# Folding the first layer norm's affine into the MoE modulation, and moving the residual seed of the MoE accumulators from the scalar engine to the vector engine

A Trainium2 kernel in raw Bass, reviewed for correctness before it was run.

## The reference

~~~python
import jax
import jax.numpy as jnp
from jax import lax
import numpy as np
D_MODEL = 1024
BATCH = 1
SEQ = 256
DEPTH = 2
D_MIX = D_MODEL
MLSTM_HEADS = 4
MLSTM_DQK = D_MODEL // 8
MLSTM_DV = D_MODEL // 8
MLSTM_WIDTH = MLSTM_HEADS * MLSTM_DV
CONV_WIDTH = D_MIX - MLSTM_WIDTH
CONV_K = 3
CHUNK = 64
N_GROUPS = 4
EXPERTS_PER_GROUP = 4
TOP_K = 2
D_EXPERT = D_MODEL // 2
ALPHA = (2 * DEPTH) ** 0.25
BETA = (8 * DEPTH) ** -0.25
LN_EPS = 1e-5
IN_SIZES = (MLSTM_HEADS * MLSTM_DQK, MLSTM_HEADS * MLSTM_DQK, MLSTM_WIDTH, MLSTM_WIDTH,
            MLSTM_HEADS, MLSTM_HEADS, CONV_WIDTH, CONV_WIDTH, CONV_WIDTH)
D_IN = sum(IN_SIZES)
kernel_name = 'hybrid_mlstm_shortconv_hiermoe_deepnorm_adaln'
def layer_norm(x, g, b):
    xf = x.astype(jnp.float32)
    mu = xf.mean(-1, keepdims=True)
    var = jnp.square(xf - mu).mean(-1, keepdims=True)
    y = (xf - mu) * lax.rsqrt(var + LN_EPS) * g.astype(jnp.float32) + b.astype(jnp.float32)
    return y.astype(x.dtype)
def head_norm(h, w):
    bsz, seq, nh, dv = h.shape
    mu = h.mean(-1, keepdims=True)
    var = jnp.square(h - mu).mean(-1, keepdims=True)
    hn = (h - mu) * lax.rsqrt(var + LN_EPS)
    return hn.reshape(bsz, seq, nh * dv) * w.astype(jnp.float32)
def mlstm_chunkwise(q, k, v, i_pre, f_pre):
    f32 = jnp.float32
    bsz, seq, nh, dk = q.shape
    dv = v.shape[-1]
    nc = seq // CHUNK
    def to_chunks(t):
        t = t.astype(f32).reshape((bsz, nc, CHUNK, nh) + t.shape[3:])
        return jnp.moveaxis(t, 3, 1)
    qc = to_chunks(q) * (dk ** -0.5)
    kc = to_chunks(k)
    vc = to_chunks(v)
    ig = to_chunks(i_pre)
    logf = jax.nn.log_sigmoid(to_chunks(f_pre))
    bcum = jnp.cumsum(logf, axis=-1)
    gtot = bcum[..., -1]
    causal = jnp.tril(jnp.ones((CHUNK, CHUNK), dtype=bool))
    dmat = jnp.where(causal, bcum[..., :, None] - bcum[..., None, :] + ig[..., None, :], -jnp.inf)
    a = gtot[..., None] - bcum + ig
    m_loc = a.max(-1)
    w_loc = jnp.exp(a - m_loc[..., None])
    c_loc = jnp.einsum('bhcsv,bhcsk->bhcvk', w_loc[..., None] * vc, kc)
    n_loc = jnp.einsum('bhcs,bhcsk->bhck', w_loc, kc)
    def step(carry, xs):
        c_st, n_st, m_st = carry
        g_c, m_c, cl, nl = xs
        m_new = jnp.maximum(g_c + m_st, m_c)
        decay = jnp.exp(g_c + m_st - m_new)
        inj = jnp.exp(m_c - m_new)
        c_new = decay[..., None, None] * c_st + inj[..., None, None] * cl
        n_new = decay[..., None] * n_st + inj[..., None] * nl
        return (c_new, n_new, m_new), (c_st, n_st, m_st)
    init = (jnp.zeros((bsz, nh, dv, dk), f32), jnp.zeros((bsz, nh, dk), f32),
            jnp.zeros((bsz, nh), f32))
    xs = (jnp.moveaxis(gtot, 2, 0), jnp.moveaxis(m_loc, 2, 0),
          jnp.moveaxis(c_loc, 2, 0), jnp.moveaxis(n_loc, 2, 0))
    _, (c_prev, n_prev, m_prev) = lax.scan(step, init, xs)
    c_prev = jnp.moveaxis(c_prev, 0, 2)
    n_prev = jnp.moveaxis(n_prev, 0, 2)
    m_prev = jnp.moveaxis(m_prev, 0, 2)
    e_inter = bcum + m_prev[..., None]
    m_t = jnp.maximum(e_inter, dmat.max(-1))
    s_mat = jnp.einsum('bhctk,bhcsk->bhcts', qc, kc) * jnp.exp(dmat - m_t[..., None])
    w_inter = jnp.exp(e_inter - m_t)
    num = (jnp.einsum('bhcts,bhcsv->bhctv', s_mat, vc)
           + w_inter[..., None] * jnp.einsum('bhcvk,bhctk->bhctv', c_prev, qc))
    den = s_mat.sum(-1) + w_inter * jnp.einsum('bhck,bhctk->bhct', n_prev, qc)
    h = num / jnp.maximum(jnp.abs(den), jnp.exp(-m_t))[..., None]
    return jnp.moveaxis(h, 1, 3).reshape(bsz, seq, nh, dv)
def short_gated_conv(b_gate, c_gate, h_in, w_conv):
    z = c_gate * h_in
    zc = lax.conv_general_dilated(z, w_conv[:, None, :], window_strides=(1,),
                                  padding=[(CONV_K - 1, 0)],
                                  dimension_numbers=('NWC', 'WIO', 'NWC'),
                                  feature_group_count=z.shape[-1])
    return b_gate * zc
def hier_moe(u, w_grp, b_grp, w_router, b_router, w_gate, w_up, w_down):
    f32 = jnp.float32
    bsz, seq, dm = u.shape
    t = u.reshape(bsz * seq, dm)
    grp_logits = (t @ w_grp + b_grp).astype(f32)
    grp_prob = jax.nn.softmax(grp_logits, axis=-1)
    grp_idx = jnp.argmax(grp_logits, axis=-1)
    grp_w = jnp.take_along_axis(grp_prob, grp_idx[:, None], axis=-1)
    exp_logits = (t @ w_router + b_router).astype(f32).reshape(-1, N_GROUPS, EXPERTS_PER_GROUP)
    sel_logits = jnp.take_along_axis(exp_logits, grp_idx[:, None, None], axis=1)[:, 0]
    top_vals, top_idx = lax.top_k(sel_logits, TOP_K)
    top_w = jax.nn.softmax(top_vals, axis=-1) * grp_w
    exp_w = jnp.einsum('tk,tke->te', top_w, jax.nn.one_hot(top_idx, EXPERTS_PER_GROUP, dtype=f32))
    comb = (jax.nn.one_hot(grp_idx, N_GROUPS, dtype=f32)[:, :, None] * exp_w[:, None, :]).astype(u.dtype)
    y = jnp.zeros_like(t)
    for gi in range(N_GROUPS):
        hg = (jax.nn.silu(jnp.einsum('td,edf->tef', t, w_gate[gi]))
              * jnp.einsum('td,edf->tef', t, w_up[gi]))
        y = y + jnp.einsum('tef,efd->td', hg * comb[:, gi, :, None], w_down[gi])
    return y.reshape(bsz, seq, dm)
def setup_inputs(seed: int = 0) -> dict:
    key = jax.random.key(seed)
    ks = jax.random.split(key, 24)
    nrm = jax.random.normal
    H = MLSTM_HEADS
    G, E, F = N_GROUPS, EXPERTS_PER_GROUP, D_EXPERT
    x = nrm(ks[0], (BATCH, SEQ, D_MODEL), jnp.float32)
    c = nrm(ks[1], (BATCH, D_MODEL), jnp.float32)
    w_ada = nrm(ks[2], (DEPTH, D_MODEL, 6 * D_MODEL)) * (0.2 * D_MODEL ** -0.5)
    b_ada = 0.02 * nrm(ks[3], (DEPTH, 6 * D_MODEL))
    w_in = nrm(ks[4], (DEPTH, D_MODEL, D_IN)) * D_MODEL ** -0.5
    b_i = 0.1 * nrm(ks[5], (DEPTH, H))
    b_f = jnp.linspace(3.0, 6.0, H)[None, :] + 0.1 * nrm(ks[6], (DEPTH, H))
    b_gates = jnp.concatenate([b_i, b_f], axis=-1)
    mh_norm_w = 1.0 + 0.02 * nrm(ks[7], (DEPTH, MLSTM_WIDTH))
    w_conv = nrm(ks[8], (DEPTH, CONV_K, CONV_WIDTH)) * CONV_K ** -0.5
    w_out = nrm(ks[9], (DEPTH, D_MIX, D_MODEL)) * (BETA * D_MIX ** -0.5)
    ln1_g = 1.0 + 0.02 * nrm(ks[10], (DEPTH, D_MODEL))
    ln1_b = 0.02 * nrm(ks[11], (DEPTH, D_MODEL))
    w_grp = nrm(ks[12], (DEPTH, D_MODEL, G)) * D_MODEL ** -0.5
    b_grp = 0.01 * nrm(ks[13], (DEPTH, G))
    w_router = nrm(ks[14], (DEPTH, D_MODEL, G * E)) * D_MODEL ** -0.5
    b_router = 0.01 * nrm(ks[15], (DEPTH, G * E))
    w_gate = nrm(ks[16], (DEPTH, G, E, D_MODEL, F)) * D_MODEL ** -0.5
    w_up = nrm(ks[17], (DEPTH, G, E, D_MODEL, F)) * D_MODEL ** -0.5
    w_down = nrm(ks[18], (DEPTH, G, E, F, D_MODEL)) * (BETA * F ** -0.5)
    ln2_g = 1.0 + 0.02 * nrm(ks[19], (DEPTH, D_MODEL))
    ln2_b = 0.02 * nrm(ks[20], (DEPTH, D_MODEL))
    return {'x': x, 'c': c, 'w_ada': w_ada, 'b_ada': b_ada, 'w_in': w_in, 'b_gates': b_gates,
            'mh_norm_w': mh_norm_w, 'w_conv': w_conv, 'w_out': w_out, 'ln1_g': ln1_g,
            'ln1_b': ln1_b, 'w_grp': w_grp, 'b_grp': b_grp, 'w_router': w_router,
            'b_router': b_router, 'w_gate': w_gate, 'w_up': w_up, 'w_down': w_down,
            'ln2_g': ln2_g, 'ln2_b': ln2_b}
def reference(x, c, w_ada, b_ada, w_in, b_gates, mh_norm_w, w_conv, w_out, ln1_g, ln1_b,
              w_grp, b_grp, w_router, b_router, w_gate, w_up, w_down, ln2_g, ln2_b):
    bsz, seq, _ = x.shape
    H = MLSTM_HEADS
    split_at = np.cumsum(IN_SIZES)[:-1].tolist()
    cond = jax.nn.silu(c)
    for l in range(DEPTH):
        mod = cond @ w_ada[l] + b_ada[l]
        sh1, sc1, gt1, sh2, sc2, gt2 = [m[:, None, :] for m in jnp.split(mod, 6, axis=-1)]
        u = x * (1 + sc1) + sh1
        proj = u @ w_in[l]
        q, k, v, o, i_pre, f_pre, cb, cc, ch = jnp.split(proj, split_at, axis=-1)
        i_pre = i_pre + b_gates[l, :H]
        f_pre = f_pre + b_gates[l, H:]
        h = mlstm_chunkwise(q.reshape(bsz, seq, H, MLSTM_DQK), k.reshape(bsz, seq, H, MLSTM_DQK),
                            v.reshape(bsz, seq, H, MLSTM_DV), i_pre, f_pre)
        h = head_norm(h, mh_norm_w[l]) * jax.nn.sigmoid(o.astype(jnp.float32))
        y_conv = short_gated_conv(cb, cc, ch, w_conv[l])
        mix = jnp.concatenate([h.astype(x.dtype), y_conv], axis=-1) @ w_out[l]
        x = layer_norm(ALPHA * x + (1 + gt1) * mix, ln1_g[l], ln1_b[l])
        u = x * (1 + sc2) + sh2
        y = hier_moe(u, w_grp[l], b_grp[l], w_router[l], b_router[l], w_gate[l], w_up[l], w_down[l])
        x = layer_norm(ALPHA * x + (1 + gt2) * y, ln2_g[l], ln2_b[l])
    return x
_drawn_inputs = setup_inputs
def setup_inputs(seed=0):
    import zlib
    import numpy as np
    out = dict(_drawn_inputs(seed))
    spreads = {}
    factors = {'mh_norm_w': 8.0, 'b_grp': 23.018, 'b_router': 20.486}
    for name, (base, spread) in spreads.items():
        noise = np.random.default_rng([zlib.crc32(name.encode()), seed]).standard_normal(out[name].shape)
        drawn = base * np.exp(spread * noise) if base else spread * noise
        out[name] = jnp.asarray(drawn.astype(out[name].dtype))
    for name, factor in factors.items():
        out[name] = (out[name] * factor).astype(out[name].dtype)
    return out
~~~

## The kernel before

This version passed the check below.

Parts that the change does not touch are left out, as marked.

~~~python
from collections import deque
from contextlib import ExitStack
import concourse.bass as bass
from concourse import mybir
ACT = mybir.ActivationFunctionType
ALU = mybir.AluOpType
AX = mybir.AxisListType
F32 = mybir.dt.float32
BF16 = mybir.dt.bfloat16
I32 = mybir.dt.int32
P = 128
HEADS = 4
EPS = 1e-5
CAP = 64
MASKED = -1e30
def trunk_kernel(nc, x, c, w_ada, b_ada, w_in, b_gates, mh_norm_w, w_conv, w_out, ln1_g, ln1_b,
                 w_grp, b_grp, w_router, b_router, w_gate, w_up, w_down, ln2_g, ln2_b, out):
    _, SEQ, D = x.shape
    DEPTH = w_in.shape[0]
    G, E, _, F = w_gate.shape[1:]
    T = SEQ // P
    KC = D // P
    FC = F // P
    DK = D // 8
    WM = HEADS * DK
    CH = WM // P
    EXPERTS = G * E
    PAIRS = EXPERTS // 2
    ROUNDS = SEQ // CAP
    NMOD = 6 * D // P
    ALPHA = float((2 * DEPTH) ** 0.25)
    SCALE = float(DK) ** -0.5
    assert DEPTH == 2 and T == 2 and DK == P and WM == 512 and 2 * CAP == P and CH == HEADS and F == 512
    RING = 6
    COLS = 512
    STREAM = [[("ada", 0, i) for i in range(4)], []]
# ... lines 37 to 42 left out
    PLACE = {}
    MOE = []
# ... lines 45 to 49 left out
    UNIT_AT = {n: unit for unit, n in PLACE.items()}
    SLOT, BEFORE, USE = [], [], []
# ... lines 52 to 60 left out
    NBLK = 24
    COL_GATES = 4 * WM
    PROJ_COL = [0, WM, 2 * WM, 3 * WM, COL_GATES + 8 + WM, COL_GATES + 8 + 2 * WM, COL_GATES + 8]
    ADA_COL = [COLS * i for i in (0, 1, 2, 3, 6, 7, 4, 5, 8, 9, 10, 11)]
    GATE1, GATE2 = 6, 10
    WEIGHED = range(4, 12)
    ctx = ExitStack()
    with ctx:
        def sb(name, shape, dt=F32):
            return ctx.enter_context(nc.sbuf_tensor(name, shape, dt))
        def sem(name):
            return ctx.enter_context(nc.semaphore(name))
        bank = [ctx.enter_context(nc.psum_tensor(f"bank{i}", [P, COLS], F32)) for i in range(8)]
# ... lines 74 to 83 left out
        last_rank = sb("last_rank", [P, G])
        ones = sb("ones", [P, P])
        partials = sb("partials", [P, P])
        fold = sb("fold", [P, G + EXPERTS])
        pick_i = sb("pick_i", [8, HEADS])
        pick_f = sb("pick_f", [8, HEADS])
        pick_negf = sb("pick_negf", [8, HEADS])
        head_row = sb("head_row", [HEADS, HEADS, P])
        slots = sb("slots", [P, CAP])
        zeros = sb("zeros", [P, COLS], BF16)
        b_gates_col = sb("b_gates_col", [8, DEPTH])
        b_route_row = sb("b_route_row", [P, DEPTH, G + EXPERTS])
        b_ada_col = sb("b_ada_col", [P, DEPTH, NMOD])
        w_conv_col = sb("w_conv_col", [P, DEPTH, 3 * CH])
        cond = sb("cond", [P, KC, 32])
        mh_w = sb("mh_w", [P, WM])
        ln_g = sb("ln_g", [P, D])
        ln_b = sb("ln_b", [P, D])
        gate_row = sb("gate_row", [P, D])
        acc = bench[:, 0:GATE2 - 4, :]
        mod = sb("mod", [P, 4, KC])
        part = bench[:, GATE2 - 4:KC, :]
        X = sb("X", [P, T, D])
        uT = sb("uT", [P, KC, SEQ])
        qT = sb("qT", [P, HEADS, SEQ])
# ... lines 109 to 111 left out
        ccT = sb("ccT", [P, CH, SEQ])
        zT = sb("zT", [P, CH, 2 + SEQ])
        gate2 = zT[:, :, 2:2 + SEQ]
        convT = sb("convT", [P, SEQ])
        mixT = sb("mixT", [P, KC, SEQ])
        gate_pre, gate_neg, gate_ln = mixT[0:8, 0, :], mixT[0:8, 1, :], mixT[0:8, 2, :]
        a_row, neg_g, neg_m = mixT[0:HEADS, 3, :], mixT[0:HEADS, 4, :], mixT[0:HEADS, 5, :]
        hb = sb("hb", [P, T, WM])
        expo = sb("expo", [P, HEADS, 3 * P])
        b_ada_rows = expo[0:NMOD, 0, 0:DEPTH * P].rearrange("r (l p) -> r l p", l=DEPTH)
        w_conv_rows = expo[0:3 * CH, 1, 0:DEPTH * P].rearrange("r (l p) -> r l p", l=DEPTH)
        c_rows = expo[0:KC, 2, 0:P]
        b_moe_rows = hb[0:4, :, :]
        cums = [sb(f"cums{i}", [8, P + SEQ]) for i in range(2)]
        maxs = [sb(f"maxs{i}", [HEADS, P + SEQ]) for i in range(2)]
        a_col = sb("a_col", [P, T, HEADS])
        exp_neg_m = sb("exp_neg_m", [P, T, HEADS])
        den = sb("den", [P, T, HEADS])
        dmax = sb("dmax", [P, T, HEADS])
        stats_h = sb("stats_h", [P, T * HEADS, 6])
        mv_h = sb("mv_h", [P, T * HEADS, 2])
        stats = sb("stats", [P, T, 4, 6])
        mv = sb("mv", [P, T, 2])
        var = sb("var", [P, 8])
        lnv = sb("lnv", [P, 8])
# ... lines 137 to 277 left out
        def expert_dma(eng, l, p, j, s, signal):
# ... lines 279 to 282 left out
            dst = ring[s][:, :, :].rearrange("p (e r) n -> p e (r n)", e=rows)
            eng.dma_start(dst, src).then_inc(signal, 16)
        def out_pieces(t, half):
            if t == 0 or half == 0:
# ... lines 287 to 290 left out
        def rows_of(c):
            o = c // 2 % 2 * COLS + c // 4 * SEQ
            return slice(o + c % 2, o + SEQ, 2)
        def load_gates(eng, l):
            eng.dma_start(b_gates_col[:, l:l + 1], b_gates[l].rearrange("(k a) -> k a", a=1)).then_inc(small_landed[l], 16)
            eng.dma_start(w_gates_sb[:, l, :, :], w_in[l].rearrange("(k p) n -> p k n", p=P)[:, :, COL_GATES:COL_GATES + 8]).then_inc(small_landed[l], 16)
        block = ctx.enter_context(nc.Block())
        @block.sync
        def _(sp):
            sp.dma_start(c_rows, c.rearrange("a (k p) -> (a k) p", p=P)).then_inc(c_landed, 16)
            for n in range(2):
                sp.dma_start(ring[n][:, :, :], unit_source(("ada", 0, n))).then_inc(landed[n], 16)
            for l in range(DEPTH):
                sp.dma_start(b_ada_rows[:, l, :], b_ada[l].rearrange("(k p) -> k p", p=P)).then_inc(cols_landed, 16)
                sp.dma_start(w_conv_rows[:, l, :], w_conv[l].rearrange("k (c p) -> (k c) p", p=P)).then_inc(cols_landed, 16)
                sp.dma_start(b_moe_rows[:, l, :], b_ada[l, 3 * D:5 * D].rearrange("(r n) -> r n", n=COLS)).then_inc(cols_landed, 16)
            for l in range(DEPTH):
                for unit in STREAM[l]:
                    n = PLACE[unit]
                    if n < 2:
                        continue
                    if unit == ("proj", 0, 0):
                        for t in range(T):
                            sp.dma_start(X[:, t, :], x[0, t * P:(t + 1) * P, :]).then_inc(x_landed, 16)
                    if BEFORE[n] is not None:
                        released(sp, BEFORE[n])
                    sp.dma_start(ring[SLOT[n]][:, :, :], unit_source(unit)).then_inc(landed[SLOT[n]], 16)
                for p in range(PAIRS):
                    for j in range(6):
                        n = MOE[l] + 6 * p + j
                        if BEFORE[n] is None:
                            sp.wait_ge(row_ext, 4 * l + 4)
                        else:
                            released(sp, BEFORE[n])
                        expert_dma(sp, l, p, j, SLOT[n], landed[SLOT[n]])
                sp.wait_ge(flag_ready, l + 1)
                more = sp.value_load(flag[0:1, l:l + 1])
                with sp.If(more != 0):
                    sp.wait_ge(main.down, 3 * PAIRS * (l + 1))
                    with sp.Fori(0, ROUNDS - 1) as r:
                        with sp.Fori(0, PAIRS) as p:
                            for j in range(6):
                                sp.wait_ge(over[l].down, 3 * (r * PAIRS + p))
                                expert_dma(sp, l, p, j, j, over_landed[l][j])
                    sp.wait_ge(over[l].down, 3 * (ROUNDS - 1) * PAIRS)
            sp.wait_ge(x_ready, 2 * T * (DEPTH - 1) + T + 1)
            sp.dma_start(out[0, 0:P, :], X[:, 0, :]).then_inc(stored, 16)
            for cols, done in in_halves:
                sp.wait_ge(done, 2 * DEPTH if done is half_ready else 2 * T * DEPTH)
                sp.dma_start(out[0, P:SEQ, cols], X[:, 1, cols]).then_inc(stored, 16)
            sp.wait_ge(stored, 16 * 3)
        @block.gpsimd
        def _(pool):
# ... lines 344 to 346 left out
            def load_gate_row(l, which):
                gt = (2, 5)[which]
                pool.dma_start(gate_row[:, :], b_ada[l, gt * D:(gt + 1) * D].partition_broadcast(P)).then_inc(gate_landed, 16)
            def load_head_weight(l):
                pool.dma_start(mh_w[:, :], mh_norm_w[l].partition_broadcast(P)).then_inc(head_landed, 16)
            def load_norm_rows(l, which):
                g, b = ((ln1_g, ln1_b), (ln2_g, ln2_b))[which]
                pool.dma_start(ln_g[:, :], g[l].partition_broadcast(P)).then_inc(rows_landed, 16)
                pool.dma_start(ln_b[:, :], b[l].partition_broadcast(P)).then_inc(rows_landed, 16)
            def load_route(i):
                pool.dma_start(b_route_row[:, i, 0:G], b_grp[i].partition_broadcast(P)).then_inc(route_landed, 16)
                pool.dma_start(b_route_row[:, i, G:G + EXPERTS], b_router[i].partition_broadcast(P)).then_inc(route_landed, 16)
                for c in range(0, KC, 2):
                    o = rows_of(c).start
                    for w, n0, n1 in ((w_grp, 0, G), (w_router, G, G + EXPERTS)):
                        pool.dma_start(w_route_sb[:, i, c:c + 2, n0:n1],
                                       w[i, o:o + SEQ, :].rearrange("(p j) n -> p j n", j=2)).then_inc(route_landed, 16)
            pool.memset(ident[:, :], 0.0).then_inc(const_step, 1)
            pool.memset(partials[:, :], 0.0).then_inc(const_step, 1)
            pool.memset(causal[:, :], 0.0).then_inc(const_step, 1)
# ... lines 367 to 374 left out
            pool.wait_ge(const_step, 9)
            select(ident[:, :], [[-1, P]], 0, 1, ALU.not_equal, 1.0).then_inc(const_step, 1)
            for r in range(4):
                pool.wait_ge(const_step, 10 + r)
# ... lines 379 to 392 left out
            pool.wait_ge(const_step, 23)
            pool.memset(tmp[:, 0:1], 0.0).then_inc(consts, 1)
            pool.memset(fold[:, :], 0.0).then_inc(const_step, 1)
            for r in range(4):
                pool.wait_ge(const_step, 24 + r)
                select(fold[:, :], [[-1, G + EXPERTS]], -32 * r, 1, ALU.not_equal, 1.0).then_inc(const_step, 1)
            for l in range(DEPTH):
                if l:
                    pool.wait_ge(x_ready, 2 * T * l)
                arrived(pool, "proj", l, 4 if l == 0 else 1)
                load_gate_row(l, 0)
                load_head_weight(l)
                if l == 0:
                    arrived(pool, "wout", l, 1)
                load_norm_rows(l, 0)
                if l == 0:
                    for i in range(DEPTH):
                        load_route(i)
                    for i in range(1, DEPTH):
                        load_gates(pool, i)
                pool.wait_ge(x_ready, 2 * T * l + T)
                load_gate_row(l, 1)
                load_norm_rows(l, 1)
        @block.tensor
        def _(pe):
            def stay_busy(n, bk=7):
                for _ in range(n):
                    pe.matmul(bank[bk][:, :], zeros[:, 0:P], zeros[:, :], start=True, stop=True)
            def ada_unit(i):
                if i >= 2:
                    pe.wait_ge(ada_part, i - 1)
                arrived(pe, "ada", 0, i)
                w = ring[slot(("ada", 0, i))]
                for kc in range(KC):
                    g = kc % 4
                    last = pe.matmul(bank[4 + i % 2][32 * g:32 * g + 32, :], cond[:, kc, :], w[:, kc, :],
                                     start=(kc < 4), stop=(kc >= 4), tile_position=(0, 32 * g))
                last.then_inc(ada_sum, 1)
            def columns(bk, i, rows, sums, done):
                for q in range(4):
                    cols, to = slice(q * P, (q + 1) * P), 4 * i + q
# ... lines 434 to 436 left out
                    last = pe.matmul(bank[bk][:, to:to + 1], sums[:, cols], rows[:, 0:1], start=True, stop=True)
                last.then_inc(done, 1)
            def gate_row_half(l, i):
                pe.wait_ge(weighed, turn(l, i))
                pe.matmul(bank[4 + i % 2][:, :], ones[:, :], weighed_sums(l, i), start=True, stop=True).then_inc(row_ext, 1)
            def four_sums(bk, l, units, done):
                for g, i in enumerate(units):
                    last = pe.matmul(bank[bk][32 * g:32 * g + 32, :], ones[:, 0:32], weighed_sums(l, i),
                                     start=True, stop=True, tile_position=(0, 32 * g))
                last.then_inc(done, 1)
            def four_columns(bk, sums, pieces, done):
                for q, cols in enumerate(pieces):
                    last = pe.transpose(bank[bk][:, q * P:(q + 1) * P], sums[:, cols], ident[:, :])
                last.then_inc(done, 1)
            def small_columns():
                pe.wait_ge(cols_landed, 16 * 3 * DEPTH)
                for i in range(DEPTH):
                    pe.transpose(bank[7][:, 64 * i:64 * i + NMOD], b_ada_rows[:, i, :], ident[0:NMOD, 0:NMOD])
                    for k in range(4):
                        pe.transpose(bank[7][:, 192 + 16 * i + 4 * k:196 + 16 * i + 4 * k],
                                     b_moe_rows[:, i, k // 2 * SEQ + k % 2:(k // 2 + 1) * SEQ:2], ident[0:4, 0:4])
                    last = pe.transpose(bank[7][:, 128 + 16 * i:128 + 16 * i + 3 * CH], w_conv_rows[:, i, :],
                                        ident[0:3 * CH, 0:3 * CH])
                last.then_inc(cols_ready, 1)
            def ada_units():
                for i in range(4):
                    ada_unit(i)
                    if i == 1:
                        small_columns()
                    stay_busy(3, 3)
                    pe.wait_ge(ada_part, i + 1)
                    columns(6, i, partials, part[:, i % 2, :], in_ext)
                    if i < 3:
# ... lines 470 to 483 left out
            def clear_quarters(bk):
                pe.matmul(bank[bk][:, 0:SEQ], zeros[:, 0:P], zeros[:, 0:SEQ], start=True, stop=False, skip_group_check=True)
            def in_quarters(bk, weights, done, tokens=slice(0, SEQ)):
                n = weights.shape[2]
                for kc in range(KC):
                    g = kc % 4
                    last = pe.matmul(bank[bk][32 * g:32 * g + n, tokens], weights[:, kc, :], uT[:, kc, tokens], start=False,
                                     stop=(kc >= 4), tile_position=(0, 32 * g), skip_group_check=True)
                last.then_inc(done, 1)
            def proj_block(l, u, b0, q):
                w = ring[slot(("proj", l, u))]
# ... lines 495 to 512 left out
            def gather(S, n, b):
# ... lines 514 to 517 left out
                for kc in range(KC):
# ... lines 519 to 524 left out
                    if kc % 4 == 3:
                        last.then_inc(S.gath, 1)
            def gate_up(bk, b, s, here, done):
                for h in range(2):
                    here(h)
                    for k in range(4):
                        for j in range(2):
                            last = pe.matmul(bank[bk][CAP * j:CAP * (j + 1), :], xg[b][:, 4 * h + k, CAP * j:CAP * (j + 1)],
                                             ring[s[h]][:, 4 * j + k, :], start=(h == 0 and k == 0),
                                             stop=(h == 1 and k == 3), tile_position=(0, CAP * j))
                    last.then_inc(done, 1)
            def hidden_T(S, n):
                pe.wait_ge(S.hh, n + 1)
# ... lines 538 to 618 left out
            for l in range(DEPTH):
# ... lines 620 to 738 left out
                pe.wait_ge(pmax_ready, l + 1)
                pe.transpose(bank[5][0:1, 0:P], pmax[:, :], ident[:, :]).then_inc(pmaxT_done, 1)
                for p in range(PAIRS):
                    pair(l, p)
# ... lines 743 to 745 left out
                with pe.If(more != 0):
                    S = over[l]
                    s = range(RING)
                    with pe.Fori(0, ROUNDS - 1) as r:
                        with pe.Fori(0, PAIRS) as p:
# ... lines 751 to 753 left out
                            pe.wait_ge(S.xg_dve, n + 1)
                            here = lambda j: pe.wait_ge(over_landed[l][j], 16 * n + 16)
                            gate_up(4, 0, s[0:2], lambda i: here(i), S.gate)
                            gate_up(5, 0, s[2:4], lambda i: here(2 + i), S.up)
# ... lines 758 to 763 left out
        def _(act):
# ... lines 765 to 769 left out
            def ada_copies():
                for i in range(4):
                    act.wait_ge(ada_sum, i + 1)
                    if i >= 2:
                        act.wait_ge(in_ext, i - 1)
                    act.activation(part[:, i % 2, :], bank[4 + i % 2][:, :], ACT.Copy).then_inc(ada_part, 1)
            def modulate_half(l, which, t, chunks):
                for i in chunks:
                    kc = by_half[i] if which else i
                    act.wait_ge(xT_ready, 8 * l + 4 * which + 2 * t + i // 4 + 1)
                    act.activation(uT[:, kc, t * P:(t + 1) * P], bank[2 * t + i // 4][:, (i % 4) * P:(i % 4 + 1) * P], ACT.Identity,
                                   bias=mod[:, 2 * which, kc:kc + 1], scale=mod[:, 2 * which + 1, kc:kc + 1]).then_inc(uT_act, 1)
            def rsqrt(first, n, ready, value, done):
                act.wait_ge(ready, value)
                link(act.activation(lnv[:, first:first + n], var[:, first:first + n], ACT.Ln))
                act.activation(rstd[:, first:first + n], lnv[:, first:first + n], ACT.Exp, scale=-0.5).then_inc(done, 1)
            def ln_rsqrt(l, which, t):
                rsqrt(t, 1, var_ready, T * (2 * l + which) + t + 1, rs_ready)
# ... lines 788 to 797 left out
            def copies(S, n):
                act.wait_ge(S.hT, n + 1)
                act.activation(hb[:, 0, :], bank[6][:, :], ACT.Copy).then_inc(S.hTc, 1)
            load_gates(act, 0)
            act.wait_ge(cT_ready, 1)
# ... lines 803 to 806 left out
            for l in range(DEPTH):
# ... lines 808 to 815 left out
                for b in range(8):
                    act.wait_ge(proj_done, NBLK * l + b + 1)
                    act.activation((qT, kT)[b // 4][:, b % 4, :], bank[4 + b % 4][:, 0:SEQ], ACT.Copy).then_inc(proj_act, 1)
                act.wait_ge(bcast_ready, l + 1)
                act.activation(exp_neg_m[:, :, :], bank[2][:, 0:16].rearrange("p (t c) -> p t c", t=T)[:, :, 0:HEADS],
# ... lines 821 to 824 left out
                for t in range(T):
# ... lines 826 to 828 left out
                    act.activation(v_ext[:, t, :, 0:DK], bank[4 + t][:, :].rearrange("p (h d) -> p h d", h=HEADS),
                                   ACT.Copy).then_inc(proj_act, 1)
                for t in range(T):
                    act.wait_ge(proj_done, NBLK * l + 11 + t)
                    act.activation(o_sig[:, t, :], bank[6 + t][:, :], ACT.Exp, scale=-1.0).then_inc(proj_act, 1)
                for q in range(CH):
                    act.wait_ge(proj_done, NBLK * l + 13 + q)
                    act.activation(ccT[:, q, :], bank[4 + q][:, 0:SEQ], ACT.Copy).then_inc(proj_act, 1)
                rsqrt(0, T * HEADS, hvar_ready, l + 1, hrs_ready)
                for b in range(2):
                    act.wait_ge(hT_done, 2 * l + b + 1)
                    act.activation(mixT[:, 2 * b:2 * b + 2, :], bank[4 + b][:, :].rearrange("p (h s) -> p h s", h=2),
                                   ACT.Copy).then_inc(hT_copied, 1)
                ln_rsqrt(l, 0, 0)
                act.wait_ge(moe_sum, l + 1)
                act.activation(moe_sums, bank[6][:, :], ACT.Copy).then_inc(moe_copied, 1)
                ln_rsqrt(l, 0, 1)
                act.wait_ge(mod_moe_ready, l + 1)
                modulate_half(l, 1, 0, range(KC))
                modulate_half(l, 1, 1, range(4))
                if l == 0:
                    act.wait_ge(early_sum, 1)
                    act.activation(early_sums, bank[7][:, :], ACT.Copy).then_inc(early_copied, 1)
                act.wait_ge(cleared, l + 1)
                act.wait_ge(x_ready, 2 * T * l + T)
                for b in range(4):
                    last = act.activation(bank[b][:, :], X[:, b // 2, b % 2 * COLS:(b % 2 + 1) * COLS], ACT.Copy, scale=ALPHA)
                last.then_inc(seeded, 1)
                act.wait_ge(dif_ready, l + 1)
                act.activation(dexp[:, :, :], dif[:, :, :], ACT.Exp).then_inc(dexp_ready, 1)
                xg_half(main, PAIRS * l, 0)
                for p in range(PAIRS):
                    n = PAIRS * l + p
                    silu(main, n)
                    if p + 1 < PAIRS:
                        xg_half(main, n + 1, (p + 1) % 2)
                    copies(main, n)
                act.wait_ge(flag_ready, l + 1)
                more = act.value_load(flag[0:1, l:l + 1])
                with act.If(more != 0):
# ... lines 869 to 877 left out
        def _(dve):
# ... lines 879 to 883 left out
            def modulate_half(l, which, t, chunks):
                for i in chunks:
                    kc = by_half[i] if which else i
                    dve.wait_ge(xT_ready, 8 * l + 4 * which + 2 * t + i // 4 + 1)
                    dve.tensor_scalar(uT[:, kc, t * P:(t + 1) * P], bank[2 * t + i // 4][:, (i % 4) * P:(i % 4 + 1) * P],
                                      mod[:, 2 * which + 1, kc:kc + 1], mod[:, 2 * which, kc:kc + 1], ALU.mult, ALU.add).then_inc(uT_dve, 1)
            def newton(first, n, ready, value):
                dve.wait_ge(ready, value)
# ... lines 892 to 928 left out
            def last_norm(l):
# ... lines 930 to 932 left out
                def moments(t, ins):
                    link(ins)
                    link(dve.bn_aggr(mv[:, t, :], stats[:, t, 0:2, :].rearrange("p a b -> p (a b)")))
                    dve.tensor_scalar(var[:, t:t + 1], mv[:, t, 1:2], EPS, None, ALU.add).then_inc(var_ready, 1)
                def centre(t):
                    for half in range(2):
                        cols = slice(half * COLS, (half + 1) * COLS)
# ... lines 940 to 942 left out
                def finish(t):
                    for cols, done in ([(slice(0, D), x_ready)], in_halves)[t]:
                        dve.scalar_tensor_tensor(out=X[:, t, cols], in0=X[:, t, cols], scalar=rstd[:, t:t + 1],
                                                 in1=ln_b[:, cols], op0=ALU.mult, op1=ALU.add).then_inc(done, 1)
                counted(0, 0)
                counted(1, 0)
                moments(0, counted(0, 1))
                moments(1, counted(1, 1))
                dve.wait_ge(rows_landed, 16 * 4 * (l + 1))
                link(centre(0))
                newton(0, 1, rs_ready, T * (2 * l + 1) + 1)
# ... lines 954 to 956 left out
                finish(1)
            def shift_scale(l, which, shift, scale, view, done):
                at = 3 * KC * which
                dve.tensor_tensor(view(mod[:, 2 * which, :]), shift, view(b_ada_col[:, l, at:at + KC]), ALU.add)
                dve.tensor_tensor(view(mod[:, 2 * which + 1, :]), scale, view(b_ada_col[:, l, at + KC:at + 2 * KC]), ALU.add).then_inc(done, 1)
            def first_shift_scale():
                shift_scale(0, 0, bank[6][:, 0:KC], bank[6][:, KC:2 * KC], lambda c: c, mod_in_ready)
            def early_shift_scale():
                dve.wait_ge(early_ext, 1)
                of = bank[7][:, :].rearrange("p (q g r) -> p g q r", q=4, g=4)[:, :, :, 0]
                shift_scale(1, 0, of[:, 0:2, :], of[:, 2:4, :], lambda c: c.rearrange("p (h q) -> p h q", h=2), mod_in_ready)
            def moe_shift_scale(l):
                dve.wait_ge(moe_ext, l + 1)
                of = bank[6][:, :].rearrange("p (m j g r) -> p m g j r", m=2, j=2, g=4)[:, :, :, :, 0]
                shift_scale(l, 1, of[:, :, 0:2, :], of[:, :, 2:4, :], lambda c: c.rearrange("p (m h j) -> p m h j", m=2, h=2),
                            mod_moe_ready)
            def first_norm(l):
                def add(t, half):
                    for piece, (mix, cols) in enumerate(out_pieces(t, half)):
                        ours = slice(half * COLS + cols.start, half * COLS + cols.stop)
                        dve.wait_ge(mix_done, 5 * l + 2 * half + t + piece + 1)
                        link(dve.tensor_tensor(tmp[:, cols], mix, gate_row[:, ours], ALU.mult))
                        link(dve.scalar_tensor_tensor(out=X[:, t, ours], in0=X[:, t, ours], scalar=ALPHA,
                                                      in1=tmp[:, cols], op0=ALU.mult, op1=ALU.add))
                        for q in range(ours.start // SEQ, ours.stop // SEQ):
                            last = dve.bn_stats(stats[:, t, q, :], X[:, t, q * SEQ:(q + 1) * SEQ])
                    link(last)
                def moments(t):
                    link(dve.bn_aggr(mv[:, t, :], stats[:, t, :, :].rearrange("p a b -> p (a b)")))
                    dve.tensor_scalar(var[:, t:t + 1], mv[:, t, 1:2], EPS, None, ALU.add).then_inc(var_ready, 1)
                def centre(t):
                    link(dve.scalar_tensor_tensor(out=X[:, t, :], in0=X[:, t, :], scalar=mv[:, t, 0:1],
                                                  in1=ln_g[:, :], op0=ALU.subtract, op1=ALU.mult))
                def finish(t):
                    newton(t, 1, rs_ready, 2 * T * l + t + 1)
                    for cols, done in ([(slice(0, D), x_ready)], in_halves)[t]:
                        dve.scalar_tensor_tensor(out=X[:, t, cols], in0=X[:, t, cols], scalar=rstd[:, t:t + 1],
                                                 in1=ln_b[:, cols], op0=ALU.mult, op1=ALU.add).then_inc(done, 1)
                add(0, 0)
                if l == 0:
                    ada_weigh(1, 3, 0, 3)
                add(1, 0)
                if l == 0:
                    ada_weigh(1, 3, 3, KC)
                add(0, 1)
                moments(0)
                dve.wait_ge(rows_landed, 16 * (4 * l + 2))
                centre(0)
                finish(0)
                add(1, 1)
                moments(1)
                moe_shift_scale(l)
                centre(1)
                finish(1)
            def build_disp(S, e0, b):
                two_of = slice(e0, e0 + 2) if isinstance(e0, int) else bass.ds(e0, 2)
                dve.tensor_tensor(disp[b][:, :, :].rearrange("p t (e s) -> p t e s", e=2),
                                  slots[:, :].unsqueeze(1).unsqueeze(1).to_broadcast([P, T, 2, CAP]),
                                  pos[:, :, two_of].unsqueeze(3).to_broadcast([P, T, 2, CAP]), ALU.is_equal).then_inc(S.disp, 1)
            def build_dispw(S, n, e0, b):
                two_of = slice(e0, e0 + 2) if isinstance(e0, int) else bass.ds(e0, 2)
                dve.wait_ge(S.disp, n + 1)
                dve.tensor_tensor(dispw[b][:, :, :].rearrange("p t (e s) -> p t e s", e=2),
                                  disp[b][:, :, :].rearrange("p t (e s) -> p t e s", e=2),
                                  comb[:, :, two_of].unsqueeze(3).to_broadcast([P, T, 2, CAP]), ALU.mult).then_inc(S.dispw, 1)
            def build(S, n, e0, b):
                build_disp(S, e0, b)
# ... lines 1024 to 1046 left out
            def down_copy(S, n):
                for half, done in ((0, S.dn_left), (1, S.dn_right)):
                    cols = slice(half * COLS, (half + 1) * COLS)
                    dve.wait_ge(S.down, 3 * n + 2 + half)
                    dve.scalar_tensor_tensor(out=dn[:, cols], in0=bank[6 + half][:, :], scalar=share[:, 0:1],
                                             in1=gate_row[:, cols], op0=ALU.mult, op1=ALU.mult).then_inc(done, 1)
                    if S is main and n % PAIRS < PAIRS - 1:
                        dve.wait_ge(done, n + 1)
                        split([d[:, cols] for d in dn_parts], dn[:, cols], dn[:, cols]).then_inc(dn_parted, 1)
            dve.memset(zeros[:, :], 0.0)
            dve.memset(v_ext[:, :, :, DK:DK + 1], 1.0)
            dve.memset(zT[:, :, 0:2], 0.0)
            for i in range(2):
                dve.memset(cums[i][:, 0:P], 0.0)
                last = dve.memset(maxs[i][:, 0:P], 0.0)
            last.then_inc(dve_consts, 1)
            dve.wait_ge(dve_consts, 1)
            dve.wait_ge(consts, 1)
            for l in range(DEPTH):
                if l == 0:
                    dve.wait_ge(cols_ready, 1)
                    for i in range(DEPTH):
                        dve.tensor_copy(b_ada_col[:, i, 0:3 * KC], bank[7][:, 64 * i:64 * i + 3 * KC])
                        for v in range(2):
                            src = bank[7][:, 192 + 16 * i:208 + 16 * i].rearrange("p (m j v i) -> p v m i j", m=2, j=2, v=2)
                            dve.tensor_copy(b_ada_col[:, i, (3 + v) * KC:(4 + v) * KC].rearrange("p (m i j) -> p m i j", m=2, i=2),
                                            src[:, v, :, :, :])
                        last = dve.tensor_copy(w_conv_col[:, i, :], bank[7][:, 128 + 16 * i:128 + 16 * i + 3 * CH])
                    last.then_inc(cols_copied, 1)
                    dve.wait_ge(cols_copied, 1)
                    for which in range(2):
                        at = 3 * KC * which + KC
                        last = dve.tensor_scalar(b_ada_col[:, :, at:at + KC], b_ada_col[:, :, at:at + KC], 1.0, None, ALU.add)
                    last.then_inc(cols_copied, 1)
                    dve.wait_ge(cols_copied, 2)
                if l == 0:
                    dve.wait_ge(in_ext, 4)
# ... lines 1084 to 1113 left out
                dve.scalar_tensor_tensor(out=neg_m, in0=bank[2][0:HEADS, SEQ:2 * SEQ], scalar=-1.0,
                                         in1=maxs[0][:, P:P + SEQ], op0=ALU.mult, op1=ALU.subtract).then_inc(rows_ready, 1)
                ada_weigh(l, 4)
                ada_weigh(l, 5)
# ... lines 1118 to 1176 left out
                link(dve.tensor_tensor(hb[:, :, :], hb[:, :, :], mh_w[:, :].unsqueeze(1).to_broadcast([P, T, WM]), ALU.mult))
                dve.tensor_tensor(hb[:, :, :], hb[:, :, :], o_sig[:, :, :], ALU.mult).then_inc(h_ready, 1)
                for q in range(CH):
                    tap = lambda k: w_conv_col[:, l, k * CH + q:k * CH + q + 1]
# ... lines 1181 to 1204 left out
                N = T * (1 + G)
# ... lines 1206 to 1237 left out
                link(dve.tensor_reduce(best[:, :, 1:3], scored, AX.X, ALU.add))
                dve.tensor_tensor(dif[:, :, G:G + 1], best[:, :, 2:3], best[:, :, 1:2], ALU.subtract).then_inc(dif_ready, 1)
                xg_half(main, PAIRS * l, 0)
                dve.wait_ge(pmaxT_done, l + 1)
# ... lines 1242 to 1245 left out
                link(dve.tensor_scalar(wsum[:, :, 1:2], dexp[:, :, G:G + 1], 1.0, None, ALU.add))
                link(dve.tensor_tensor(wsum[:, :, 0:1], wsum[:, :, 0:1], wsum[:, :, 1:2], ALU.mult))
                link(dve.reciprocal(wsum[:, :, 0:1], wsum[:, :, 0:1]))
                link(dve.tensor_tensor(comb[:, :, :], flat(chosen2), dexp[:, :, G:G + 1].to_broadcast([P, T, EXPERTS]), ALU.mult))
                link(dve.tensor_tensor(comb[:, :, :], comb[:, :, :], flat(chosen1), ALU.add))
                link(dve.tensor_tensor(comb[:, :, :], comb[:, :, :], wsum[:, :, 0:1].to_broadcast([P, T, EXPERTS]), ALU.mult))
                build_dispw(main, PAIRS * l, 0, 0)
                build(main, PAIRS * l + 1, 2, 1)
                for p in range(PAIRS):
                    n, b = PAIRS * l + p, p % 2
                    if p + 1 < PAIRS:
                        xg_half(main, n + 1, 1 - b)
                    hidden(main, n)
                    combine_copy(main, n, b)
                    if p + 2 < PAIRS:
                        build(main, n + 2, 2 * p + 4, b)
                    if p == 0:
                        gate_row_2(l)
                    down_copy(main, n)
                more = dve.value_load(flag[0:1, l:l + 1])
                with dve.If(more != 0):
                    S = over[l]
                    with dve.Fori(0, ROUNDS - 1) as r:
                        dve.wait_ge(S.disp, r * PAIRS)
                        dve.tensor_scalar(pos[:, :, :], pos[:, :, :], -float(CAP), None, ALU.add).then_inc(S.added, 1)
# ... lines 1271 to 1282 left out
_INS = ['x', 'c', 'w_ada', 'b_ada', 'w_in', 'b_gates', 'mh_norm_w', 'w_conv', 'w_out', 'ln1_g', 'ln1_b',
        'w_grp', 'b_grp', 'w_router', 'b_router', 'w_gate', 'w_up', 'w_down', 'ln2_g', 'ln2_b']
def kernel(**inputs):
# ... lines 1286 to 1291 left out
    for name in _INS:
        a = _np.ascontiguousarray(inputs[name])
        arrays[f"in_{name}_dram"] = a
        args.append(nc.dram_tensor(f"in_{name}_dram", a.shape, _mybir.dt.from_np(a.dtype), kind="ExternalInput").ap())
    args.append(nc.dram_tensor("out_dram", arrays["in_x_dram"].shape, _mybir.dt.float32, kind="ExternalOutput").ap())
# ... lines 1297 to 1300 left out
~~~

## The change

After the first norm, X now holds only the centred and scaled rows. The gain and bias of `ln1` are multiplied into the MoE shift and scale columns, so the vector engine no longer makes a full-width pass with `ln_g` and `ln_b` on the critical path. The residual `ALPHA * (X * g + b)` is rebuilt where it is needed, when the four MoE accumulator banks are seeded, and this runs on the vector engine during the first expert pair. The small column loads are merged into five DMAs, and `ln1_g` and `ln1_b` travel through the same transposes as the MoE biases.

~~~diff
--- before.py
+++ after.py
@@ -92,9 +92,11 @@
         slots = sb("slots", [P, CAP])
         zeros = sb("zeros", [P, COLS], BF16)
         b_gates_col = sb("b_gates_col", [8, DEPTH])
         b_route_row = sb("b_route_row", [P, DEPTH, G + EXPERTS])
-        b_ada_col = sb("b_ada_col", [P, DEPTH, NMOD])
+        b_ada_col = sb("b_ada_col", [P, DEPTH, 7 * KC])
+        scale2 = sb("scale2", [P, KC])
+        offset2 = sb("offset2", [P, KC])
         w_conv_col = sb("w_conv_col", [P, DEPTH, 3 * CH])
         cond = sb("cond", [P, KC, 32])
         mh_w = sb("mh_w", [P, WM])
         ln_g = sb("ln_g", [P, D])
@@ -120,9 +122,9 @@
         expo = sb("expo", [P, HEADS, 3 * P])
         b_ada_rows = expo[0:NMOD, 0, 0:DEPTH * P].rearrange("r (l p) -> r l p", l=DEPTH)
         w_conv_rows = expo[0:3 * CH, 1, 0:DEPTH * P].rearrange("r (l p) -> r l p", l=DEPTH)
         c_rows = expo[0:KC, 2, 0:P]
-        b_moe_rows = hb[0:4, :, :]
+        b_moe_rows = hb[0:8, :, :]
         cums = [sb(f"cums{i}", [8, P + SEQ]) for i in range(2)]
         maxs = [sb(f"maxs{i}", [HEADS, P + SEQ]) for i in range(2)]
         a_col = sb("a_col", [P, T, HEADS])
         exp_neg_m = sb("exp_neg_m", [P, T, HEADS])
@@ -299,12 +301,13 @@
         def _(sp):
             sp.dma_start(c_rows, c.rearrange("a (k p) -> (a k) p", p=P)).then_inc(c_landed, 16)
             for n in range(2):
                 sp.dma_start(ring[n][:, :, :], unit_source(("ada", 0, n))).then_inc(landed[n], 16)
-            for l in range(DEPTH):
-                sp.dma_start(b_ada_rows[:, l, :], b_ada[l].rearrange("(k p) -> k p", p=P)).then_inc(cols_landed, 16)
-                sp.dma_start(w_conv_rows[:, l, :], w_conv[l].rearrange("k (c p) -> (k c) p", p=P)).then_inc(cols_landed, 16)
-                sp.dma_start(b_moe_rows[:, l, :], b_ada[l, 3 * D:5 * D].rearrange("(r n) -> r n", n=COLS)).then_inc(cols_landed, 16)
+            sp.dma_start(b_ada_rows, b_ada.rearrange("l (k p) -> k l p", p=P)).then_inc(cols_landed, 16)
+            sp.dma_start(w_conv_rows, w_conv.rearrange("l k (c p) -> (k c) l p", p=P)).then_inc(cols_landed, 16)
+            sp.dma_start(b_moe_rows[0:4, :, :], b_ada[:, 3 * D:5 * D].rearrange("l (r n) -> r l n", n=COLS)).then_inc(cols_landed, 16)
+            sp.dma_start(b_moe_rows[4:6, :, :], ln1_g.rearrange("l (r n) -> r l n", n=COLS)).then_inc(cols_landed, 16)
+            sp.dma_start(b_moe_rows[6:8, :, :], ln1_b.rearrange("l (r n) -> r l n", n=COLS)).then_inc(cols_landed, 16)
             for l in range(DEPTH):
                 for unit in STREAM[l]:
                     n = PLACE[unit]
                     if n < 2:
@@ -411,8 +414,9 @@
                     for i in range(1, DEPTH):
                         load_gates(pool, i)
                 pool.wait_ge(x_ready, 2 * T * l + T)
                 load_gate_row(l, 1)
+                pool.wait_ge(seeded, l + 1)
                 load_norm_rows(l, 1)
         @block.tensor
         def _(pe):
             def stay_busy(n, bk=7):
@@ -448,14 +452,14 @@
                 for q, cols in enumerate(pieces):
                     last = pe.transpose(bank[bk][:, q * P:(q + 1) * P], sums[:, cols], ident[:, :])
                 last.then_inc(done, 1)
             def small_columns():
-                pe.wait_ge(cols_landed, 16 * 3 * DEPTH)
+                pe.wait_ge(cols_landed, 16 * 5)
                 for i in range(DEPTH):
                     pe.transpose(bank[7][:, 64 * i:64 * i + NMOD], b_ada_rows[:, i, :], ident[0:NMOD, 0:NMOD])
                     for k in range(4):
-                        pe.transpose(bank[7][:, 192 + 16 * i + 4 * k:196 + 16 * i + 4 * k],
-                                     b_moe_rows[:, i, k // 2 * SEQ + k % 2:(k // 2 + 1) * SEQ:2], ident[0:4, 0:4])
+                        pe.transpose(bank[7][:, 192 + 32 * i + 8 * k:200 + 32 * i + 8 * k],
+                                     b_moe_rows[:, i, k // 2 * SEQ + k % 2:(k // 2 + 1) * SEQ:2], ident[0:8, 0:8])
                     last = pe.transpose(bank[7][:, 128 + 16 * i:128 + 16 * i + 3 * CH], w_conv_rows[:, i, :],
                                         ident[0:3 * CH, 0:3 * CH])
                 last.then_inc(cols_ready, 1)
             def ada_units():
@@ -848,13 +852,8 @@
                 modulate_half(l, 1, 1, range(4))
                 if l == 0:
                     act.wait_ge(early_sum, 1)
                     act.activation(early_sums, bank[7][:, :], ACT.Copy).then_inc(early_copied, 1)
-                act.wait_ge(cleared, l + 1)
-                act.wait_ge(x_ready, 2 * T * l + T)
-                for b in range(4):
-                    last = act.activation(bank[b][:, :], X[:, b // 2, b % 2 * COLS:(b % 2 + 1) * COLS], ACT.Copy, scale=ALPHA)
-                last.then_inc(seeded, 1)
                 act.wait_ge(dif_ready, l + 1)
                 act.activation(dexp[:, :, :], dif[:, :, :], ACT.Exp).then_inc(dexp_ready, 1)
                 xg_half(main, PAIRS * l, 0)
                 for p in range(PAIRS):
@@ -967,10 +966,15 @@
                 shift_scale(1, 0, of[:, 0:2, :], of[:, 2:4, :], lambda c: c.rearrange("p (h q) -> p h q", h=2), mod_in_ready)
             def moe_shift_scale(l):
                 dve.wait_ge(moe_ext, l + 1)
                 of = bank[6][:, :].rearrange("p (m j g r) -> p m g j r", m=2, j=2, g=4)[:, :, :, :, 0]
-                shift_scale(l, 1, of[:, :, 0:2, :], of[:, :, 2:4, :], lambda c: c.rearrange("p (m h j) -> p m h j", m=2, h=2),
-                            mod_moe_ready)
+                view = lambda c: c.rearrange("p (m h j) -> p m h j", m=2, h=2)
+                shift, scale, weight, offset = [b_ada_col[:, l, (3 + v) * KC:(4 + v) * KC] for v in range(4)]
+                link(dve.tensor_tensor(view(scale2[:, :]), of[:, :, 2:4, :], view(scale), ALU.add))
+                dve.tensor_tensor(mod[:, 3, :], scale2[:, :], weight, ALU.mult)
+                dve.tensor_tensor(view(mod[:, 2, :]), of[:, :, 0:2, :], view(shift), ALU.add)
+                link(dve.tensor_tensor(offset2[:, :], scale2[:, :], offset, ALU.mult))
+                dve.tensor_tensor(mod[:, 2, :], mod[:, 2, :], offset2[:, :], ALU.add).then_inc(mod_moe_ready, 1)
             def first_norm(l):
                 def add(t, half):
                     for piece, (mix, cols) in enumerate(out_pieces(t, half)):
                         ours = slice(half * COLS + cols.start, half * COLS + cols.stop)
@@ -983,32 +987,36 @@
                     link(last)
                 def moments(t):
                     link(dve.bn_aggr(mv[:, t, :], stats[:, t, :, :].rearrange("p a b -> p (a b)")))
                     dve.tensor_scalar(var[:, t:t + 1], mv[:, t, 1:2], EPS, None, ALU.add).then_inc(var_ready, 1)
-                def centre(t):
-                    link(dve.scalar_tensor_tensor(out=X[:, t, :], in0=X[:, t, :], scalar=mv[:, t, 0:1],
-                                                  in1=ln_g[:, :], op0=ALU.subtract, op1=ALU.mult))
                 def finish(t):
                     newton(t, 1, rs_ready, 2 * T * l + t + 1)
                     for cols, done in ([(slice(0, D), x_ready)], in_halves)[t]:
-                        dve.scalar_tensor_tensor(out=X[:, t, cols], in0=X[:, t, cols], scalar=rstd[:, t:t + 1],
-                                                 in1=ln_b[:, cols], op0=ALU.mult, op1=ALU.add).then_inc(done, 1)
+                        dve.tensor_scalar(X[:, t, cols], X[:, t, cols], mv[:, t, 0:1], rstd[:, t:t + 1],
+                                          ALU.subtract, ALU.mult).then_inc(done, 1)
                 add(0, 0)
                 if l == 0:
                     ada_weigh(1, 3, 0, 3)
                 add(1, 0)
                 if l == 0:
                     ada_weigh(1, 3, 3, KC)
                 add(0, 1)
                 moments(0)
-                dve.wait_ge(rows_landed, 16 * (4 * l + 2))
-                centre(0)
                 finish(0)
                 add(1, 1)
                 moments(1)
                 moe_shift_scale(l)
-                centre(1)
                 finish(1)
+            def seed(l):
+                dve.wait_ge(rows_landed, 16 * (4 * l + 2))
+                dve.wait_ge(cleared, l + 1)
+                for b in range(4):
+                    cols = slice(b % 2 * COLS, (b % 2 + 1) * COLS)
+                    link(dve.scalar_tensor_tensor(out=tmp[:, :], in0=X[:, b // 2, cols], scalar=ALPHA, in1=ln_g[:, cols],
+                                                  op0=ALU.mult, op1=ALU.mult))
+                    last = dve.scalar_tensor_tensor(out=bank[b][:, :], in0=ln_b[:, cols], scalar=ALPHA, in1=tmp[:, :],
+                                                    op0=ALU.mult, op1=ALU.add)
+                last.then_inc(seeded, 1)
             def build_disp(S, e0, b):
                 two_of = slice(e0, e0 + 2) if isinstance(e0, int) else bass.ds(e0, 2)
                 dve.tensor_tensor(disp[b][:, :, :].rearrange("p t (e s) -> p t e s", e=2),
                                   slots[:, :].unsqueeze(1).unsqueeze(1).to_broadcast([P, T, 2, CAP]),
@@ -1066,10 +1074,10 @@
                 if l == 0:
                     dve.wait_ge(cols_ready, 1)
                     for i in range(DEPTH):
                         dve.tensor_copy(b_ada_col[:, i, 0:3 * KC], bank[7][:, 64 * i:64 * i + 3 * KC])
-                        for v in range(2):
-                            src = bank[7][:, 192 + 16 * i:208 + 16 * i].rearrange("p (m j v i) -> p v m i j", m=2, j=2, v=2)
+                        for v in range(4):
+                            src = bank[7][:, 192 + 32 * i:224 + 32 * i].rearrange("p (m j v i) -> p v m i j", m=2, j=2, v=4)
                             dve.tensor_copy(b_ada_col[:, i, (3 + v) * KC:(4 + v) * KC].rearrange("p (m i j) -> p m i j", m=2, i=2),
                                             src[:, v, :, :, :])
                         last = dve.tensor_copy(w_conv_col[:, i, :], bank[7][:, 128 + 16 * i:128 + 16 * i + 3 * CH])
                     last.then_inc(cols_copied, 1)
@@ -1254,8 +1262,10 @@
                 for p in range(PAIRS):
                     n, b = PAIRS * l + p, p % 2
                     if p + 1 < PAIRS:
                         xg_half(main, n + 1, 1 - b)
+                    if p == 0:
+                        seed(l)
                     hidden(main, n)
                     combine_copy(main, n, b)
                     if p + 2 < PAIRS:
                         build(main, n + 2, 2 * p + 4, b)
~~~

## The check

The check is the build for the chip, then a run in the instruction-level simulator with its race detector on. The run must end, and the outputs must be finite and agree with the reference within bounds. The ways it can end:

A. it passes
B. a data race: two accesses to the same memory (SBUF, PSUM or DRAM) that nothing orders, a PSUM bank conflict among them
C. a semaphore race: a wait that different increments can meet, or an increment or clear that is not ordered with a wait and can change what the wait sees
D. deadlock or hang: instructions wait on each other for ever, whether the build finds the cycle, the simulator stops, or the run times out
E. NaN or inf turns up in an output or on the way
F. wrong values: finite, but they differ from the reference by more than the check allows
G. a read of memory that was never written or still holds another tile's data, or an access out of bounds
H. the build refuses the kernel: no space, an operand or instruction that the hardware rules do not allow, or a check of the builder such as low-precision accumulation
I. the chip stops the program with an error

## The review, before the run

**Column layout.** `b_moe_rows` now has eight rows: shift halves 0-1, scale 2-3, `ln1_g` 4-5, `ln1_b` 6-7.
- Transpose k writes bank 7 at `192 + 32*i + 8*k`, which is 192..255 over both layers. This is clear of 0..111 and 128..155.
- With k = 2m+j and row = 2v+i, the column is 16m+8j+2v+i. That is exactly `"p (m j v i)"` with v=4.
- The destination index 4m+2i+j selects feature 512i+256m+j+2p, which agrees with `rows_of`.
- `b_ada_col` has 7*KC columns and every one is written. The +1 still falls on KC..2KC and 4KC..5KC, so gain and bias are untouched.

**Loads.** Five DMAs of 16 match `16 * 5`. The source and destination shapes agree: [48,2,128], [12,2,128], [4,2,512] and [2,2,512] twice. The `(k c)` merge is regular, since 512 = 4*128. `hb` is reused after `cols_ready`, as before.

**Modulation algebra.** (Xn*g+b)*s+sh equals Xn*(g*s)+(b*s+sh), and the code computes this.
- `scale2` is linked before both of its readers.
- `mod[:, 2, :]` is followed by the linked `offset2` instruction before it is read back. A later completion covering an earlier write is already relied on, in `bn_stats` followed by `link(last)`.
- Each instruction that reads PSUM has one PSUM tensor input, as the PSUM page requires of VectorE.
- `mod_moe_ready` still gets one increment per layer, after the last read of bank 6.

**First norm.** `tensor_scalar(X, X, mean, rstd, subtract, mult)` has its mean linked in `moments`. X is linked in `add`, and `newton` already had to leave `rstd` safe for the old `finish`. The counts on `x_ready` and the half semaphore are unchanged.

**Row buffers.** `seed` waits for `16 * (4*l + 2)`, the ln1 pair of that layer. Pool cannot issue the ln2 rows until `pool.wait_ge(seeded, l + 1)`. The signalled instruction is the last reader of `ln_b`, and all `ln_g` reads are linked before it. `load_gate_row(l, 1)` stands before that wait, so `gate_row_2` does not depend on it. `last_norm` still waits for all four row DMAs.

**Seeding.** Banks 0-3 are written after `cleared`. The PE zero matmuls therefore leave the written bits as they were for the scalar engine's seed, and vector writes do not change those bits (PSUM page). The values are ALPHA*X*g, then ALPHA*b added. X is not overwritten before `last_norm`, which runs on the same engine.

**Deadlock.** The vector engine seeds after `xg_half(main, n + 1, 1 - b)` and before `hidden(main, n)`. That is safe if the PE waits on `seeded` only at its first combine, after gathering pair 1. That combine needs `down_copy`, which follows the seed. `cleared` already preceded the scalar engine's `dexp`, which the vector engine consumes before the loop, so that wait is met. A PE wait before the second gather would hang, but the natural place is the accumulation itself.

**Same-engine hazards.** In `seed`, the second instruction reads `tmp` without a link, and the next trip writes `tmp`. This is write-after-read on an in-order engine. The VectorE page says the next op starts only once the pipe has emptied, and its warning concerns read-after-write. The read-after-write on `tmp` is linked.

**Scalar engine.** It loses two waits. Its later work is gated by `dif_ready`, the gathers and the PE, so nothing visible needed them.

**Space and numerics.** About 128 more bytes per partition are used. Rounding differs only at fp32 level, so a changed expert choice is unlikely.

The place that deserves the least trust is `seed(l)`: its position against the PE wait on `seeded`, and the reuse of `tmp`.

A 83%, B 6%, C 1%, D 4%, E 0.5%, F 3%, G 0.5%, H 1.5%, I 0.5%.

Forecast: A

## The result

The version failed with a data race.

~~~text
RaceCondition: Single-core race (core 0)
WRITE(tmp) without proper synchronization with prior op READ(tmp) which is DVE instruction #322, but this WRITE is only synchronized with DVE instructions through #321.
Prior Instruction I-4559 : DVE TensorScalarPtr wait:S[dve_step]>=174 out=[dt.float32@bank0_set:[[512, 128], [1, 512]]] in=[dt.float32@ln_b_set:[[1024, 128], [1, 512]], 1.4142135623730951, dt.float32@tmp_set:[[512, 128], [1, 512]]] op0=AluOpType.mult reverse0=False op1=AluOpType.add reverse1=False apply_transpose=False is_tensor_scalar_addr=False is_scalar_tensor_tensor=True is_tensor_tensor_scan=False negate_second_output=False 
Current Instruction I-4560 : DVE TensorScalarPtr out=[dt.float32@tmp_set:[[512, 128], [1, 512]]] in=[dt.float32@X_set+512:[[2048, 128], [1, 512]], 1.4142135623730951, dt.float32@ln_g_set+512:[[1024, 128], [1, 512]]] op0=AluOpType.mult reverse0=False op1=AluOpType.mult reverse1=False apply_transpose=False is_tensor_scalar_addr=False is_scalar_tensor_tensor=True is_tensor_tensor_scan=False negate_second_output=False  update:S[dve_step]++1
~~~

## The repair

A later version passed the same check. Against the failing version:

~~~diff
--- before.py
+++ after.py
@@ -1009,18 +1009,20 @@
             def seed(l):
                 dve.wait_ge(rows_landed, 16 * (4 * l + 2))
                 dve.wait_ge(cleared, l + 1)
                 for b in range(4):
                     cols = slice(b % 2 * COLS, (b % 2 + 1) * COLS)
                     link(dve.scalar_tensor_tensor(out=tmp[:, :], in0=X[:, b // 2, cols], scalar=ALPHA, in1=ln_g[:, cols],
                                                   op0=ALU.mult, op1=ALU.mult))
                     last = dve.scalar_tensor_tensor(out=bank[b][:, :], in0=ln_b[:, cols], scalar=ALPHA, in1=tmp[:, :],
                                                     op0=ALU.mult, op1=ALU.add)
+                    if b < 3:
+                        link(last)
                 last.then_inc(seeded, 1)
             def build_disp(S, e0, b):
                 two_of = slice(e0, e0 + 2) if isinstance(e0, int) else bass.ds(e0, 2)
                 dve.tensor_tensor(disp[b][:, :, :].rearrange("p t (e s) -> p t e s", e=2),
                                   slots[:, :].unsqueeze(1).unsqueeze(1).to_broadcast([P, T, 2, CAP]),
                                   pos[:, :, two_of].unsqueeze(3).to_broadcast([P, T, 2, CAP]), ALU.is_equal).then_inc(S.disp, 1)
             def build_dispw(S, n, e0, b):
                 two_of = slice(e0, e0 + 2) if isinstance(e0, int) else bass.ds(e0, 2)
                 dve.wait_ge(S.disp, n + 1)
~~~

## Why

The fault is the reuse of the one scratch tile `tmp` in the loop of `seed(l)`. Each trip issues two vector instructions:

- `link(dve.scalar_tensor_tensor(out=tmp[:, :], ...))` writes `tmp`.
- `last = dve.scalar_tensor_tensor(out=bank[b][:, :], in0=ln_b[:, cols], ..., in1=tmp[:, :], ...)` reads it.

Only the first is linked. The second carries no increment on trips 0, 1 and 2, because `last.then_inc(seeded, 1)` stands after the loop and reaches only trip 3. For those three trips no semaphore records that the read of `tmp` has finished before the next trip writes the same 512 columns.

The message can be placed from its operands. The prior instruction writes `bank0` and reads `ln_b_set` with no offset, so it is the second instruction of trip b = 0. The current one reads `X_set+512` and `ln_g_set+512` and writes `tmp`, so it is the first instruction of trip b = 1, where `b // 2` is 0 and `cols` starts at 512.

The prior instruction waits for `S[dve_step]>=174`, which fits the link on the `tmp` write just before it. That orders the read after the write and accounts for "through #321". The prior instruction, #322, prints no update. The current one prints no wait, only its own `update:S[dve_step]++1`. So the write of trip 1 is ordered behind #321 but not behind #322.

Trips 1 to 2 and 2 to 3 have the same form. The run stopped at the first pair and does not show them.

The repair adds two lines, `if b < 3:` and `link(last)`. The read of `tmp` now also goes through `link`, as its writer does, so the next trip's write waits until the read is complete. This is a real ordering by completion and not a silenced check, and the version with it passed. Trip 3 needs no link inside the loop, since no further trip rewrites `tmp` there, and its instruction carries the `seeded` increment.

The repair touches nothing else. These parts of the change stand unchanged in the passing version:

- the eight-row bias transposes and the merged loads
- the folded modulation
- the `seeded` wait on the gpsimd queue
- the position of `seed(l)` before `hidden(main, n)`

The body of `link` is not printed. That it increments `dve_step` and makes the next vector instruction wait is read from the two printed instructions. Two alternating scratch tiles would remove this adjacent conflict; whether the link on the second write would then order the third write behind the first read was not run. The message does not say which layer the pair belongs to.

## On a chip

The evidence does not settle whether the chip would go wrong. The Trainium skill's page "VectorE: DVE Perf Modes" says the drain between vector operations is not a data-visibility fence and reports measured stale data for same-engine read-after-write, but it reports no case of a later write overtaking an earlier read. With an in-order queue harm may be unlikely, but nothing shown proves the unlinked order safe.

## The review in hindsight

The review found the exact place and then closed it wrongly: "This is write-after-read on an in-order engine. The VectorE page says the next op starts only once the pipe has emptied, and its warning concerns read-after-write." It assumed that issue order on one engine counts as ordering for the race detector. The same page says the drain is no visibility fence and that a next operation which is not held starts earlier.

Counting increments would have shown the gap. Inside the loop only the writer of `tmp` goes through `link`, and `last.then_inc(seeded, 1)` reaches one trip in four. No wait could therefore cover the reads of trips 0 to 2 before the next trip's write. The older `add` in `first_norm` also rewrites `tmp` piece by piece, and there the instruction that reads `tmp` is linked as well as the one that writes it. That link also serves `bn_stats`, so it was a hint rather than proof.

The review named "the reuse of `tmp`" among the places of least trust, yet gave B only 6%. Its findings on layout, algebra, row buffers and the seed's position agree with the repaired version, which kept all of those lines and passed.

## What to carry to other kernels

When a loop reuses one scratch buffer, check two edges per trip: write before read, and read before the next trip's write. This check's race detector refused a missing second edge even though both instructions sit on the same engine. An increment placed after the loop on `last` comes from the final trip's instruction, too late to order an earlier trip's read before the next trip's write, so for every earlier trip look, before the next writer, for an explicit drain, or for a signal on the reader or on a later vector instruction and a wait for it.
